# A change to a kernel

A Trainium2 kernel in Tile. Each change is traced through the code before it is run; then its result is given, and at the end why.

## The inputs

From the reference program:

~~~python
D_MODEL = 1024
BATCH = 1
SEQ = 256
DEPTH = 2
N_MIXERS = 2
SB_HEADS = 16
SB_HEAD_DIM = D_MODEL // SB_HEADS
Q_BLOCK = 128
D_RNN = (D_MODEL * 5) // 4
LRU_BLOCKS = 10
LRU_BLOCK_W = D_RNN // LRU_BLOCKS
CONV_W = 4
LRU_C = 8.0
D_FF = ((8 * D_MODEL // 3 + 127) // 128) * 128
N_SUB = 3
MACARON_W = 0.5
EPS = 1e-6
N_SB_LAYERS = (DEPTH + 1) // 2
N_LRU_LAYERS = DEPTH // 2
kernel_name = "hybrid_stickbreak_rglru_macaron_adaln"
_drawn_inputs = setup_inputs
def setup_inputs(seed: int = 0) -> dict:
    key = jax.random.key(seed)
    ks = jax.random.split(key, 24)
    D = D_MODEL
    f32 = jnp.float32
    nrm = lambda k, shape, s: jax.random.normal(k, shape, f32) * s
    x = nrm(ks[0], (BATCH, SEQ, D), 1.0)
    c = nrm(ks[1], (BATCH, D), 1.0)
    mod_w = nrm(ks[2], (DEPTH, D, N_SUB * 3 * D), 0.2 * D ** -0.5)
    mod_b = nrm(ks[3], (DEPTH, N_SUB * 3 * D), 0.05)
    norm_g = 1.0 + nrm(ks[4], (DEPTH, N_SUB, D), 0.02)
    ffn_w_gu = nrm(ks[5], (DEPTH, 2, D, 2 * D_FF), D ** -0.5)
    ffn_w_down = nrm(ks[6], (DEPTH, 2, D_FF, D), D_FF ** -0.5)
    sb_w_qkv = nrm(ks[7], (N_SB_LAYERS, D, 3 * D), D ** -0.5)
    sb_w_o = nrm(ks[8], (N_SB_LAYERS, D, D), D ** -0.5)
    lru_w_in = nrm(ks[9], (N_LRU_LAYERS, D, 2 * D_RNN), D ** -0.5)
    lru_conv_w = nrm(ks[10], (N_LRU_LAYERS, CONV_W, D_RNN), CONV_W ** -0.5)
    lru_conv_b = nrm(ks[11], (N_LRU_LAYERS, D_RNN), 0.02)
    lru_w_r = nrm(ks[12], (N_LRU_LAYERS, LRU_BLOCKS, LRU_BLOCK_W, LRU_BLOCK_W), LRU_BLOCK_W ** -0.5)
    lru_b_r = nrm(ks[13], (N_LRU_LAYERS, D_RNN), 0.1)
    lru_w_i = nrm(ks[14], (N_LRU_LAYERS, LRU_BLOCKS, LRU_BLOCK_W, LRU_BLOCK_W), LRU_BLOCK_W ** -0.5)
    lru_b_i = nrm(ks[15], (N_LRU_LAYERS, D_RNN), 0.1)
    a_c = jax.random.uniform(ks[16], (N_LRU_LAYERS, D_RNN), f32, 0.9, 0.999)
    a0 = a_c ** (1.0 / LRU_C)
    lru_lambda = jnp.log(a0) - jnp.log1p(-a0)
    lru_w_out = nrm(ks[17], (N_LRU_LAYERS, D_RNN, D), D_RNN ** -0.5)
    final_norm_g = 1.0 + nrm(ks[18], (D,), 0.02)
    return {"x": x, "c": c, "mod_w": mod_w, "mod_b": mod_b, "norm_g": norm_g,
            "ffn_w_gu": ffn_w_gu, "ffn_w_down": ffn_w_down,
            "sb_w_qkv": sb_w_qkv, "sb_w_o": sb_w_o,
            "lru_w_in": lru_w_in, "lru_conv_w": lru_conv_w, "lru_conv_b": lru_conv_b,
            "lru_w_r": lru_w_r, "lru_b_r": lru_b_r, "lru_w_i": lru_w_i, "lru_b_i": lru_b_i,
            "lru_lambda": lru_lambda, "lru_w_out": lru_w_out, "final_norm_g": final_norm_g}
def setup_inputs(seed=0):
    import zlib
    import numpy as np
    out = dict(_drawn_inputs(seed))
    spreads = {}
    factors = {'lru_b_r': 8.0, 'lru_b_i': 3.405, 'final_norm_g': 2.909}
    for name, (base, spread) in spreads.items():
        noise = np.random.default_rng([zlib.crc32(name.encode()), seed]).standard_normal(out[name].shape)
        drawn = base * np.exp(spread * noise) if base else spread * noise
        out[name] = __import__('jax').numpy.asarray(drawn.astype(out[name].dtype))
    for name, factor in factors.items():
        out[name] = (out[name] * factor).astype(out[name].dtype)
    return out
~~~

## The kernel

This version passes the check below. Parts that the changes do not touch are left out, as marked.

~~~python
from contextlib import ExitStack
import concourse.bass as bass
import concourse.tile as tile
from concourse import mybir
from concourse._compat import with_exitstack
F32 = mybir.dt.float32
F32R = mybir.dt.float32r
BF16 = mybir.dt.bfloat16
AF = mybir.ActivationFunctionType
ALU = mybir.AluOpType
# ... lines 11 to 17 stand in the diff
NF = DFF // P
DR = 1280
NR = DR // P
NB = NR // 2
S = 384
# ... lines 23 to 26 left out
CH = 2048
# ... lines 28 to 30 left out
OFF_MB = OFF_NG + 6 * KD
OFF_FG = OFF_MB + 2 * 9 * KD
OFF_CW = OFF_FG + KD
OFF_CB = OFF_CW + 4 * NR
OFF_BR = OFF_CB + NR
OFF_BI = OFF_BR + NR
OFF_LAM = OFF_BI + NR
NPAR = OFF_LAM + NR
# ... lines 39 to 47 left out
CELL = P
class Space:
    def __init__(self, name, cells, view, prev=()):
        self.name, self.cells, self.view, self.prev = name, cells, view, prev
        self.queue, self.head, self.live = [], 0, 0
# ... lines 53 to 55 left out
    def fit(self, n):
        best = None
        for a in range(self.cells - n + 1):
            part = self.free[a : a + n]
# ... lines 60 to 67 left out
class Buf:
    def __init__(self, space=None, n=1, ap=None, name=""):
        self.space, self.n, self.fixed, self.name = space, n, ap, name
        self.at, self.uses, self.hist, self.all = None, 0, {}, []
    def __call__(self):
        return self.fixed if self.fixed is not None else self.space.view(self.at, self.n)
# ... lines 74 to 78 left out
class Program:
# ... lines 80 to 82 left out
    def op(self, eng, cost, fn, r=(), w=(), after=(), table=None):
        o = Op()
        o.eng, o.cost, o.fn, o.table = eng, cost, fn, table
# ... lines 86 to 90 left out
        for acc, write in ((r, False), (w, True)):
# ... lines 92 to 132 left out
    def schedule(self):
# ... lines 134 to 149 left out
        table = None
        order = []
# ... lines 152 to 166 left out
        while len(order) < len(ops):
# ... lines 168 to 190 left out
            t, _, o = best
            cand[o.eng].remove(o)
            if o.table is not None and o.table != table:
                t = max(t, free["ACT"] + TABLE_NS)
                table = o.table
            o.start, o.end = t, t + o.cost
            free[o.eng] = o.end
            for b in o.allocs:
                sp = b.space
# ... lines 200 to 204 left out
            for b in o.bufs:
                b.uses -= 1
                if b.uses == 0 and b.space is not None:
                    sp = b.space
# ... lines 209 to 214 left out
                else:
                    b.rel = max(getattr(b, "rel", 0.0), o.end + 120.0)
            for s, data in o.succ:
                s.left -= 1
                s.ready = max(s.ready, o.end + self.lag(o, s, data))
                if not s.left:
                    cand[s.eng].append(s)
            order.append(o)
        return sorted(order, key=lambda o: o.start)
def c_act(n, psum=False, ptr=0):
    return (51.0 if psum else 93.0) + 0.8333 * n + 93.0 * ptr
# ... lines 226 to 232 stand in the diff
def trunk(ctx, tc, xT, cb, par, modw, gu0, gu, wdn, qk, wv, wo, win, wri, wout, out):
    nc = tc.nc
    act, dve, pe, pool, sp = nc.scalar, nc.vector, nc.tensor, nc.gpsimd, nc.sync
    ctx.enter_context(tc.manual_schedule())
    pr = Program()
    const = ctx.enter_context(tc.tile_pool(name="const", bufs=1))
    psum = ctx.enter_context(tc.tile_pool(name="ps", bufs=1, space=PSUM))
    def f32(ap):
        return ap.bitcast(F32)
    def ring(name, n, cols, dt=F32, pl=const):
        tiles = [pl.tile([P, cols], dt, tag=f"{name}{i}", name=f"{name}{i}") for i in range(n)]
        return Space(name, n, lambda at, _: tiles[at]), tiles
    banks, _ = ring("bank", 8, 512, pl=psum)
    banks.exclusive = True
    rawr, _ = ring("raw", 3, CH)
# ... lines 248 to 261 stand in the diff
    def new_phase(r_cells, f_cells):
        k = len(phases)
        prev = phases[-1]["spaces"] if phases else ()
        ph = {"size": (r_cells, f_cells)}
        def view(which):
            def v(at, n):
                enter(k)
                return phase["tiles"][which][:, at * CELL : (at + n) * CELL]
            return v
        ph["spaces"] = tuple(
            Space(f"ph{k}{n}", c, view(i), prev) for i, (n, c) in enumerate((("r", r_cells), ("f", f_cells))))
        phases.append(ph)
        return ph["spaces"]
    def enter(k):
# ... lines 276 to 281 left out
        pl = st.enter_context(tc.tile_pool(name=f"ph{k}", bufs=1, reuse_waits="tile"))
        tiles = []
        for n, c, dt in zip("rf", phases[k]["size"], (F32R, F32)):
            tiles.append(pl.tile([P, c * CELL], dt, name=f"arena{n}{k}") if c else None)
        phase.update(tiles=tiles, stack=st, now=k)
    def fixed(name, cols, dt=F32):
        return const.tile([P, cols], dt, tag=name, name=name)
    x = [Buf(ap=fixed(f"x{d}", T)) for d in range(KD)]
    cact = Buf(ap=fixed("cact", D))
    pars = Buf(ap=fixed("pars", NPAR))
    eps_t = fixed("eps", 1)
# ... lines 293 to 303 stand in the diff
        pool.memset(t[:, 0:4], 0.0)
    tri = fixed("tri", P, F32R)
# ... lines 306 to 312 stand in the diff
    psp = Buf(ap=fixed("psp", NR))
    def col(off, n=1):
        return pars()[:, off : off + n]
    def dma(dst, src, n, w):
        return pr.op("DMA", c_dma(n), lambda: sp.dma_start(dst(), src), w=w)
    def A(o, i, f, n, r, w, table=None, psum=False, ptr=0, after=(), **kw):
        def fn():
            act.activation(o(), i(), f, **{k: (v() if callable(v) else v) for k, v in kw.items()})
        return pr.op("ACT", c_act(n, psum, ptr), fn, r, w, after, table)
    def V(fn, n, r, w, cost=None):
        return pr.op("DVE", cost or c_dve(n), fn, r, w)
    def load(src, n, name):
        raw = Buf(rawr, name=f"raw_{name}")
        dma(lambda: raw()[:, :n], src, n, [raw])
        res = []
        for a in range(0, n, HALF):
            m = min(n - a, HALF)
            h, lo = Buf(whr, name=f"wh_{name}"), Buf(wlr, name=f"wl_{name}")
            def fh(h=h, a=a, m=m):
                act.activation(h()[:, :m], raw()[:, a : a + m], AF.Copy)
            def fl(h=h, lo=lo, a=a, m=m):
                dve.tensor_tensor(lo()[:, :m], raw()[:, a : a + m], f32(h()[:, :m]), ALU.subtract)
            pr.op("ACT", c_act(m), fh, [raw], [h])
            V(fl, m, [raw, h], [lo])
            res.append((h, lo))
        return res
    class Acc:
        def __init__(self, name):
            self.b = Buf(banks, name=name)
            self.started = False
        def group(self, part, o, w, wc, xs, xc, stop, parts=(None,), passes=(0, 1, 2)):
            b = self.b
            start = not self.started
            self.started = True
            wh, wl = w
            xh, xl = xs
            def fn():
                seq = ((wh, xh), (wh, xl), (wl, xh))
                for n, i in enumerate(passes):
                    u, v = seq[i]
                    pe.matmul(o(b()), wc(u()), xc(v()), start=start and n == 0, stop=stop and n == len(passes) - 1,
                              skip_group_check=True)
            n = xs_n[0]
            rd = [wh, wl] + [(t, q) for t in (xh, xl) for q in parts]
            if not start:
                rd.append((b, "start"))
            wr = [(b, part)] + ([(b, "start")] if start else [])
            return pr.op("PE", c_mm(n, len(passes)), fn, rd, wr)
    xs_n = [T]
# ... lines 362 to 370 stand in the diff
        if key not in mraw:
            mraw[key] = Buf(ap=fixed(f"mr{l}{s}{w}", KD))
            mfin[key] = Buf(ap=fixed(f"mf{l}{s}{w}", KD))
        m = mraw[key]
# ... lines 375 to 382 stand in the diff
        rr = [(m, t) for t in range(t0, t0 + n)]
        ww = [(f, t) for t in range(t0, t0 + n)]
        mi = lambda: m()[:, t0 : t0 + n]
        fo = lambda: f()[:, t0 : t0 + n]
        if w == 0:
            V(lambda: dve.tensor_tensor(fo(), mi(), col(b, n), ALU.add), n, rr + [pars], ww)
            return
        V(lambda: dve.tensor_tensor(mi(), mi(), col(b, n), ALU.add), n, rr + [pars], rr)
        if w == 1:
            g = OFF_NG + (l * 3 + s) * KD + t0
            V(lambda: dve.scalar_tensor_tensor(fo(), mi(), 1.0, col(g, n), ALU.add, ALU.mult), n, rr + [pars], ww)
        else:
            wt = MAC if s != 1 else 1.0
            V(lambda: dve.tensor_scalar(fo(), mi(), 1.0, wt, ALU.add, ALU.mult), n, rr, ww)
    def mods(l, s, ws):
        for w in ws:
# ... lines 399 to 512 stand in the diff
        V(lambda: dve.tensor_tensor(y[1](), a(), f32(y[0]()), ALU.subtract), n, [a, y[0]], [y[1]])
    def ffn(l, s, nxt, hook):
# ... lines 515 to 559 stand in the diff
        V(lambda: dve.tensor_scalar(nlam(), col(OFF_LAM, NR), -1.0, 0.0, ALU.mult, ALU.max), NR, [pars], [nlam])
# ... lines 561 to 567 stand in the diff
        def v_mm(fp, tb):
# ... lines 569 to 575 stand in the diff
                acc.started = True
# ... lines 577 to 585 stand in the diff
            b = acc.b
            y = Buf(R, 4, name=f"vh{fp}"), Buf(R, 4, name=f"vl{fp}")
            rd = [(b, 0), (b, 1)]
            A(y[0], b, AF.Copy, 512, rd, [y[0]], psum=True)
# ... lines 590 to 684 stand in the diff
        def tail(c):
            hook(8 + c)
            if c == 0:
                values(6)
                sums(7)
# ... lines 690 to 706 stand in the diff
            for tap in range(1, 4):
                V(lambda tap=tap: dve.scalar_tensor_tensor(c(), xb()[:, 1 + tap : 1 + tap + T],
                                                           col(OFF_CW + tap * NR + n), c(), ALU.mult, ALU.add), T,
                  [xb, pars, c], [c])
            y = Buf(R, 2, name=f"ch{n}"), Buf(R, 2, name=f"cl{n}")
            split(y, c, T)
            return y
        def gates(n, y):
            acc = Acc(f"ri{n}")
# ... lines 716 to 719 left out
            for g in range(2):
                c0 = (n % 4) * 256 + g * P
                group(acc, (g, 0), lambda b, g=g: b[:, g * T : (g + 1) * T], w[0],
                      lambda u, c0=c0: u[:, c0 : c0 + P], y, lambda v: v, T, True)
            b = acc.b
            r = rr[n] = Buf(F, 2, name=f"r{n}")
            i = Buf(sgr)
            sig.append(A(r, lambda: b()[:, :T], AF.Sigmoid, T, [(b, (0, 0)), pars], [r], table="sig", psum=True, ptr=1,
                         bias=lambda: col(OFF_BR + n)))
            sig.append(A(i, lambda: b()[:, T:], AF.Sigmoid, T, [(b, (1, 0)), pars], [i], table="sig", psum=True, ptr=1,
                         bias=lambda: col(OFF_BI + n)))
            t = th[n] = Buf(F, 2, name=f"th{n}")
# ... lines 732 to 762 stand in the diff
        for n in range(NR):
            r, t = rr[n], th[n]
            exps.append(A(r, r, AF.Exp, T, [r, nsp], [r], table="exp", ptr=1, scale=lambda n=n: nsp()[:, n : n + 1],
                          after=sig))
            q = Buf(ar)
            A(q, r, AF.Square, T, [r], [q])
            V(lambda q=q, t=t: dve.scalar_tensor_tensor(t(), q(), 1.0, t(), ALU.add, ALU.mult), T, [q, t], [t])
        for n in range(NR):
            r, t, c = rr[n], th[n], xc[n]
            sqs.append(A(t, t, AF.Sqrt, T, [t], [t], table="sqrt", after=exps))
            V(lambda c=c, t=t: dve.tensor_tensor(c(), c(), t(), ALU.mult), T, [c, t], [c])
            V(lambda c=c, t=t, r=r: dve.tensor_tensor_scan(t(), r(), c(), 0.0, ALU.mult, ALU.add), T, [c, r], [t])
        for n in range(NR):
            g, t = gt[n], th[n]
            A(g, g, AF.Gelu_apprx_tanh, T, [g], [g], table="gelu", after=sqs)
            a = Buf(ar)
            V(lambda a=a, g=g, t=t: dve.tensor_tensor(a(), t(), g(), ALU.mult), T, [t, g], [a])
            y = Buf(R, 2, name=f"yh{n}"), Buf(R, 2, name=f"yl{n}")
# ... lines 781 to 806 stand in the diff
        1: [(i, (0, 2, 1), i) for i in range(KD)] + [(i + 4, (0, 2, 0), i) for i in range(KD)],
        2: [(i, (0, 2, 2), i) for i in range(KD)] + [(4 + 2 * i, (1, 0, 1), i) for i in range(KD)]
        + [(6 + 2 * i, (1, 0, 0), i) for i in range(KD)] + [(8 + 2 * i, (1, 0, 2), i) for i in range(KD)]
# ... lines 810 to 814 left out
    def hook(ph):
        left = sorted(plan[ph], key=lambda e: e[0])
        def fn(pos):
            while left and left[0][0] <= pos:
                _, key, t = left.pop(0)
                mod_tile(*key, t)
                if t == KD - 1:
                    mod_final(*key)
        return fn
    ffn(0, 0, (0, 1), hook(0))
    attention(0, 1, (0, 2), hook(1))
    ffn(0, 2, (1, 0), hook(2))
# ... lines 827 to 832 stand in the diff
    load_after, now, last = {}, None, None
    for o in acts:
        if o.table is None:
            continue
        if o.table != now:
            load_after.setdefault(last, []).append(o.table)
            now = o.table
# ... lines 840 to 847 left out
def _layout(i):
    import numpy as np
    def cols(v):
# ... lines 851 to 859 left out
    gu = i["ffn_w_gu"].reshape(4, KD, P, 2, NF, P)
# ... lines 861 to 874 left out
def kernel(**inputs):
# ... lines 876 to 881 left out
    for name in _INS:
        a = laid[name]
        arrays[f"in_{name}"] = a
        args.append(nc.dram_tensor(f"in_{name}", a.shape, mybir.dt.from_np(a.dtype), kind="ExternalInput").ap())
    args.append(nc.dram_tensor("out_0", (P, KD, T), F32, kind="ExternalOutput").ap())
# ... lines 887 to 891 left out
~~~

## The check

Each version is built for the chip and then run in the instruction-level simulator with its race detector on. The run must end, and the outputs must be finite and agree with the reference within bounds. A version can fail by a data race, a semaphore race, a deadlock, NaN or inf, wrong values, a read of memory that it has not written, or a refusal by the build. The simulator fills memory that was never written with NaN and refuses most reads of bytes that still belong to an earlier tile. Tile gives a tile its slot at its first write; tiles of one tag take their slots in the order in which the code first writes them, while other ready work may be reordered; a deadlock over slots is found when the kernel is built.

## Change 1, to the kernel above

~~~diff
--- before.py
+++ after.py
@@ -11,7 +11,7 @@
 PSUM = bass.MemoryType.PSUM
 P = 128
 T = 256
-TH = 128
+TX = T + 2
 D = 1024
 KD = D // P
 DFF = 2816
@@ -226,7 +226,7 @@
 def c_dve(n):
     return 68.0 + 1.042 * n
 def c_mm(n, passes=3):
-    return passes * (n / 2.4 + 2.6)
+    return passes * (max(n, 256) / 2.4 + 2.5)
 def c_dma(n):
     return n * P * 4 / 360.0 + 20.0
 @with_exitstack
@@ -248,14 +248,15 @@
     modr, _ = ring("rawm", 3, D)
     whr, _ = ring("wh", 7, HALF, F32R)
     wlr, _ = ring("wl", 7, HALF, F32R)
-    hxr, _ = ring("hx", 16, T, F32R)
-    sqr, _ = ring("sq", 4, TH)
-    ssqr, _ = ring("ssq", 3, TH)
-    rmsr, _ = ring("rms", 2, TH)
-    rstr, _ = ring("rst", 3, TH)
-    hpr, _ = ring("hpre", 4, TH)
+    hxr, _ = ring("hx", 20, TX, F32R)
+    sqr, _ = ring("sq", 2, T)
+    ssqr, _ = ring("ssq", 2, T)
+    rmsr, _ = ring("rms", 1, T)
+    rstr, _ = ring("rst", 1, T)
+    hpr, _ = ring("hpre", 3, T)
+    bcr, _ = ring("bc", 2, 2)
     sgr, _ = ring("sg", 3, T)
-    ar, _ = ring("a", 3, T)
+    ar, at = ring("a", 3, T)
     xbr, xbt = ring("xb", 2, T + 4)
     phase = {"tiles": None, "stack": None, "now": -1}
     phases = []
@@ -293,11 +294,11 @@
     pool.memset(eps_t, EPS)
     ones = fixed("ones", P)
     pool.memset(ones, 1.0)
-    tri32 = fixed("tri32", P)
+    tri32 = at[0][:, :P]
     pool.affine_select(tri32, ones, [[-1, P]], ALU.is_ge, 0.0, base=0, channel_multiplier=1)
     mask = fixed("mask", S)
     pool.memset(mask, 0.0)
-    for o in (0, 256):
+    for o in (0, T):
         pool.affine_select(mask[:, o : o + P], mask[:, o : o + P], [[1, P]], ALU.is_gt, NEG,
                            base=0, channel_multiplier=-1)
     for t in xbt:
@@ -306,7 +307,6 @@
     dve.tensor_copy(tri, tri32)
     one_r = fixed("one_r", P, F32R)
     dve.tensor_copy(one_r, ones)
-    junk = fixed("junk", D, BF16)
     lam = Buf(ap=fixed("lam", NR))
     nlam = Buf(ap=fixed("nlam", NR))
     nsp = Buf(ap=fixed("nsp", NR))
@@ -362,9 +362,6 @@
     def group(acc, part, o, w, wc, xs, xc, n, stop, parts=(None,)):
         xs_n[0] = n
         return acc.group(part, o, w, wc, xs, xc, stop, parts)
-    ALLC = slice(None)
-    def hs(h):
-        return slice(h * TH, (h + 1) * TH)
     mraw, mfin = {}, {}
     def mod_tile(l, s, w, t):
         key = (l, s, w)
@@ -375,8 +372,8 @@
         raw = Buf(modr)
         dma(raw, modw[l, (s * 3 + w) * KD + t], D, [raw])
         def fn():
-            dve.scalar_tensor_tensor(junk, raw(), 1.0, cact(), ALU.mult, ALU.mult, accum_out=m()[:, t : t + 1])
-        V(fn, D, [raw, cact], [(m, t)])
+            dve.scalar_tensor_tensor(raw(), raw(), 1.0, cact(), ALU.mult, ALU.mult, accum_out=m()[:, t : t + 1])
+        V(fn, D, [raw, cact], [raw, (m, t)])
     def mod_final(l, s, w, t0=0, n=KD):
         m, f = mraw[l, s, w], mfin[l, s, w]
         b = OFF_MB + (l * 9 + s * 3 + w) * KD + t0
@@ -399,114 +396,114 @@
             for t in range(KD):
                 mod_tile(l, s, w, t)
             mod_final(l, s, w)
-    ssq, hcur = {}, {}
-    def add_square(gen, d, h):
-        xi = lambda: x[d]()[:, hs(h)]
+    ssq, hcur, gcur = {}, {}, {}
+    def add_square(gen, d):
         if d == 0:
-            q = ssq[gen, h] = Buf(ssqr)
-            A(q, xi, AF.Square, TH, [(x[d], h)], [q])
+            q = ssq[gen] = Buf(ssqr)
+            A(q, x[d], AF.Square, T, [x[d]], [q])
             return
         q = Buf(sqr)
-        A(q, xi, AF.Square, TH, [(x[d], h)], [q])
+        A(q, x[d], AF.Square, T, [x[d]], [q])
         if d < KD - 1:
-            a = ssq[gen, h]
-            V(lambda: dve.tensor_tensor(a(), a(), q(), ALU.add), TH, [q, a], [a])
+            a = ssq[gen]
+            V(lambda: dve.tensor_tensor(a(), a(), q(), ALU.add), T, [q, a], [a])
         else:
-            ssq[gen, h] = (ssq[gen, h], q)
-    def rstd(gen, h):
-        a, q = ssq.pop((gen, h))
+            ssq[gen] = (ssq[gen], q)
+    def rstd(gen):
+        a, q = ssq.pop(gen)
         b = Buf(banks)
-        pr.op("PE", c_mm(TH, 4), lambda: pe.matmul(b()[:, :TH], ones, a(), start=True, stop=False), [a], [b])
-        pr.op("PE", c_mm(TH, 4), lambda: pe.matmul(b()[:, :TH], ones, q(), start=False, stop=True), [q, b], [b])
+        pr.op("PE", c_mm(T, 4), lambda: pe.matmul(b()[:, :T], ones, a(), start=True, stop=False), [a], [b])
+        pr.op("PE", c_mm(T, 4), lambda: pe.matmul(b()[:, :T], ones, q(), start=False, stop=True), [q, b], [b])
         r = Buf(rmsr)
-        A(r, lambda: b()[:, :TH], AF.Sqrt, TH, [b], [r], table="sqrt", psum=True, ptr=1, bias=eps_t, scale=1.0 / D)
+        A(r, lambda: b()[:, :T], AF.Sqrt, T, [b], [r], table="sqrt", psum=True, ptr=1, bias=eps_t, scale=1.0 / D)
         o = Buf(rstr)
-        V(lambda: dve.reciprocal(o(), r()), TH, [r], [o], cost=70 + 6.27 * TH)
+        V(lambda: dve.reciprocal(o(), r()), T, [r], [o], cost=70 + 6.27 * T)
         return o
-    def h_tiles(gen):
-        hcur[gen] = [(Buf(hxr), Buf(hxr)) for _ in range(KD)]
-        return hcur[gen]
-    def norm_chunk(gen, d, h, q):
-        l, s = gen
-        hp = Buf(hpr)
-        gs, sh = mfin[l, s, 1], mfin[l, s, 0]
-        hh, hl = hcur[gen][d]
+    def scaled(gen, d):
+        gs, sh = mfin[gen + (1,)], mfin[gen + (0,)]
+        hi, lo = Buf(hxr), Buf(hxr)
+        gcur.setdefault(gen, []).append((hi, lo))
         c = slice(d, d + 1)
-        V(lambda: dve.scalar_tensor_tensor(hp(), x[d]()[:, hs(h)], gs()[:, c], q(), ALU.mult, ALU.mult), TH,
-          [(x[d], h), (gs, d), q], [hp])
-        A(lambda: hh()[:, hs(h)], hp, AF.Identity, TH, [hp, (sh, d)], [(hh, h)], ptr=1, bias=lambda: sh()[:, c])
-        V(lambda: dve.scalar_tensor_tensor(hl()[:, hs(h)], hp(), sh()[:, c], f32(hh()[:, hs(h)]), ALU.add,
-                                           ALU.subtract), TH, [hp, (sh, d), (hh, h)], [(hl, h)])
-    def norm_half(gen, h):
-        q = rstd(gen, h)
-        if gen not in hcur:
-            h_tiles(gen)
+        shc = lambda: sh()[:, c].to_broadcast([P, 2])
+        A(lambda: hi()[:, T:], shc, AF.Copy, 2, [(sh, d)], [(hi, 1)])
+        V(lambda: dve.tensor_tensor(lo()[:, T:], shc(), f32(hi()[:, T:]), ALU.subtract), 2, [(sh, d), (hi, 1)], [(lo, 1)])
+        A(lambda: hi()[:, :T], x[d], AF.Copy, T, [x[d], (gs, d)], [(hi, 0)], ptr=1, scale=lambda: gs()[:, c])
+        V(lambda: dve.scalar_tensor_tensor(lo()[:, :T], x[d](), gs()[:, c], f32(hi()[:, :T]), ALU.mult, ALU.subtract), T,
+          [x[d], (gs, d), (hi, 0)], [(lo, 0)])
+    def norm_chunk(gen, d, q):
+        gs, sh = mfin[gen + (1,)], mfin[gen + (0,)]
+        hp, hi, lo = Buf(hpr), Buf(hxr), Buf(hxr)
+        hcur.setdefault(gen, []).append((hi, lo))
+        c = slice(d, d + 1)
+        V(lambda: dve.scalar_tensor_tensor(hp(), x[d](), gs()[:, c], q(), ALU.mult, ALU.mult), T, [x[d], (gs, d), q], [hp])
+        A(lambda: hi()[:, :T], hp, AF.Identity, T, [hp, (sh, d)], [hi], ptr=1, bias=lambda: sh()[:, c])
+        V(lambda: dve.scalar_tensor_tensor(lo()[:, :T], hp(), sh()[:, c], f32(hi()[:, :T]), ALU.add, ALU.subtract), T,
+          [hp, (sh, d), hi], [lo])
+    def norm(gen, q):
         for d in range(KD):
-            norm_chunk(gen, d, h, q)
+            norm_chunk(gen, d, q)
     def down(l, s, nxt, srcs, ys, nlast, hook=None):
-        accs = [Acc(f"acc_{l}_{s}_{i}") for i in range(4)]
+        accs = [Acc(f"acc_{l}_{s}_{i}") for i in range(5)]
+        place = [(accs[d // 2], d % 2) for d in range(7)] + [(accs[4], 0)]
         gate = mfin[l, s, 2]
         n = len(srcs)
         ws = []
-        def residual(d, h, b, part, cols):
-            c = ALLC if h is None else hs(h)
-            xs = [(x[d], q) for q in ((0, 1) if h is None else (h,))]
+        def step(d, k):
+            acc, j = place[d]
+            group(acc, j, lambda b: b[:, j * T : (j + 1) * T], ws[k], lambda u: u[:, d * P : (d + 1) * P], ys(k),
+                  lambda v: v[:, :T], T, k == 2 * n - 1)
+        def residual(d):
+            acc, j = place[d]
             def fn():
-                o = x[d]()[:, c]
-                dve.scalar_tensor_tensor(o, b()[:, cols], gate()[:, d : d + 1], o, ALU.mult, ALU.add)
-            V(fn, cols.stop - cols.start, [(b, part), (gate, d)] + xs, xs)
+                dve.scalar_tensor_tensor(x[d](), acc.b()[:, j * T : (j + 1) * T], gate()[:, d : d + 1], x[d](), ALU.mult,
+                                         ALU.add)
+            V(fn, T, [(acc.b, j), (gate, d), x[d]], [x[d]])
+            add_square(nxt, d)
+            if nxt != "end":
+                scaled(nxt, d)
         for c in range(n):
             ws += load(srcs[c], CH, f"dn_{l}_{s}_{c}")
             if hook is not None:
                 hook(c)
-            if c >= n - nlast:
-                continue
-            for d in range(KD):
-                i, j = divmod(d, 2)
-                for k in (2 * c, 2 * c + 1):
-                    group(accs[i], (j, 0), lambda b, j=j: b[:, j * T : (j + 1) * T], ws[k],
-                          lambda u, d=d: u[:, d * P : (d + 1) * P], ys(k), lambda v: v, T, k == 2 * (n - nlast) - 1)
-                if j == 1 and c == n - nlast - 1:
-                    for d2 in (d - 1, d):
-                        residual(d2, None, accs[i].b, (d2 % 2, 0), slice((d2 % 2) * T, (d2 % 2 + 1) * T))
-        for h in range(2):
-            for i in range(KD // 2):
-                acc = Acc(f"acc2_{l}_{s}_{h}_{i}")
-                b = acc.b
-                for j in range(2):
-                    d = 2 * i + j
-                    for k in range(2 * (n - nlast), 2 * n):
-                        group(acc, (j, 0), lambda b, j=j: b[:, j * TH : (j + 1) * TH], ws[k],
-                              lambda u, d=d: u[:, d * P : (d + 1) * P], ys(k), lambda v, h=h: v[:, hs(h)], TH,
-                              k == 2 * n - 1)
-                for j in range(2):
-                    residual(2 * i + j, h, b, (j, 0), slice(j * TH, (j + 1) * TH))
-                    add_square(nxt, 2 * i + j, h)
-            if nxt == "end":
-                final_half(h)
-            else:
-                norm_half(nxt, h)
-    def up(accs, regions, ws, hx_, halves):
-        if halves:
-            order = [(i, h) for h in range(2) for i in range(len(accs))]
-        else:
-            order = [(i, None) for i in range(len(accs))]
-        for i, h in order:
-            for k in range(KD):
-                for g in range(regions):
-                    c0 = (k % 4) * 256 + g * P
-                    n = T if h is None else TH
-                    a = g * T + (h or 0) * TH
-                    group(accs[i], (g, h or 0) if halves else (g, 0), lambda b, a=a, n=n: b[:, a : a + n], ws[i][k // 4],
-                          lambda u, c0=c0: u[:, c0 : c0 + P], hx_[k],
-                          (lambda v: v) if h is None else (lambda v, h=h: v[:, hs(h)]), n, k == KD - 1,
-                          parts=(0, 1) if h is None else (h,))
-    def swiglu_tile(acc, y, halves):
+            if c < n - nlast:
+                for d in range(KD):
+                    for k in (2 * c, 2 * c + 1):
+                        step(d, k)
+        for ds in ((0, 1), (2, 3), (4, 5), (6,), (7,)):
+            for d in ds:
+                for k in range(2 * (n - nlast), 2 * n):
+                    step(d, k)
+            for d in ds:
+                residual(d)
+    def up(acc, ws, hx_):
+        for k in range(KD):
+            for g in range(2):
+                c0 = (k % 4) * 256 + g * P
+                group(acc, (g, 0), lambda b, g=g: b[:, g * T : (g + 1) * T], ws[k // 4],
+                      lambda u, c0=c0: u[:, c0 : c0 + P], hx_[k], lambda v: v[:, :T], T, k == KD - 1)
+    def up_first(gen, ws):
+        accs = [Acc(f"first_{gen}_{g}") for g in range(2)]
+        gx = gcur.pop(gen)
+        for k in range(KD):
+            for g in range(2):
+                c0 = (k % 4) * 256 + g * P
+                group(accs[g], 0, lambda b: b[:, :TX], ws[k // 4], lambda u, c0=c0: u[:, c0 : c0 + P], gx[k],
+                      lambda v: v, TX, k == KD - 1, parts=(0, 1))
+        q = rstd(gen)
+        col2 = Buf(bcr)
+        def evict(g):
+            b, t = accs[g].b, Buf(hpr)
+            V(lambda: dve.tensor_copy(col2()[:, g : g + 1], b()[:, T : T + 1]), 1, [b], [(col2, g)])
+            V(lambda: dve.tensor_tensor(t(), b()[:, :T], q(), ALU.mult), T, [b, q], [t])
+            return t, (col2, g), lambda: col2()[:, g : g + 1]
+        ts = [evict(g) for g in range(2)]
+        norm(gen, q)
+        return ts
+    def swiglu_tile(acc, y):
         b = acc.b
         sg, a = Buf(sgr), Buf(ar)
-        pa = lambda g: [(b, (g, h)) for h in range(2 if halves else 1)]
-        A(sg, lambda: b()[:, :T], AF.Silu, T, pa(0), [sg], table="silu", psum=True)
-        V(lambda: dve.tensor_tensor(a(), b()[:, T:], sg(), ALU.mult), T, pa(1) + [sg], [a])
+        A(sg, lambda: b()[:, :T], AF.Silu, T, [(b, (0, 0))], [sg], table="silu", psum=True)
+        V(lambda: dve.tensor_tensor(a(), b()[:, T:], sg(), ALU.mult), T, [(b, (1, 0)), sg], [a])
         split(y, a, T)
     def split(y, a, n):
         A(y[0], a, AF.Copy, n, [a], [y[0]])
@@ -515,45 +512,42 @@
         j = 2 * l + (s == 2)
         R, F = new_phase(2 * NF * 2, 0)
         ys = []
-        f0 = 0
+        def tile_out():
+            ys.append((Buf(R, 2), Buf(R, 2)))
+            return ys[-1]
         if j == 0:
             f0 = SQ
             accs = [Acc(f"g0_{f}") for f in range(SQ)]
-            q = [rstd((0, 0), h) for h in range(2)]
-            hx_ = h_tiles((0, 0))
+            q = rstd((0, 0))
             for k in range(KD):
                 for w in (1, 0):
                     mod_tile(0, 0, w, k)
                     mod_final(0, 0, w, k, 1)
-                for h in range(2):
-                    norm_chunk((0, 0), k, h, q[h])
+                norm_chunk((0, 0), k, q)
                 ws = load(gu0[k], CH, f"gu0_{k}")
                 for f in range(SQ):
                     for g in range(2):
                         c0 = ((f % 4) * 2 + g) * P
                         group(accs[f], (g, 0), lambda b, g=g: b[:, g * T : (g + 1) * T], ws[f // 4],
-                              lambda u, c0=c0: u[:, c0 : c0 + P], hx_[k], lambda v: v, T, k == KD - 1, parts=(0, 1))
+                              lambda u, c0=c0: u[:, c0 : c0 + P], hcur[0, 0][k], lambda v: v[:, :T], T, k == KD - 1)
             for f in range(SQ):
-                y = Buf(R, 2, name=f"ah{f}"), Buf(R, 2, name=f"al{f}")
-                swiglu_tile(accs[f], y, False)
-                ys.append(y)
-        hx_ = hcur[l, s]
-        f = f0
-        while f < NF:
+                swiglu_tile(accs[f], tile_out())
+        else:
+            f0 = 1
+            (g, gr, gc), (u, ur, uc) = up_first((l, s), load(gu[j, 0], CH, f"gu_{j}_0"))
+            sg, a = Buf(sgr), Buf(ar)
+            A(sg, g, AF.Silu, T, [g, gr], [sg], table="silu", ptr=1, bias=gc)
+            V(lambda: dve.scalar_tensor_tensor(a(), u(), uc(), sg(), ALU.add, ALU.mult), T, [u, ur, sg], [a])
+            split(tile_out(), a, T)
+        for f in range(f0, NF):
             hook(f)
-            m = 2 if f == 0 else 1
-            accs = [Acc(f"g_{j}_{f + i}") for i in range(m)]
-            ws = [load(gu[j, f + i], CH, f"gu_{j}_{f + i}") for i in range(m)]
-            up(accs, 2, ws, hx_, m == 2)
-            for i in range(m):
-                y = Buf(R, 2, name=f"ah{f}"), Buf(R, 2, name=f"al{f}")
-                swiglu_tile(accs[i], y, m == 2)
-                ys.append(y)
-            f += m
+            acc = Acc(f"g_{j}_{f}")
+            up(acc, load(gu[j, f], CH, f"gu_{j}_{f}"), hcur[l, s])
+            swiglu_tile(acc, tile_out())
         down(l, s, nxt, [wdn[j, :, 2 * c : 2 * c + 2, :].rearrange("p k d -> p (k d)") for c in range(NF // 2)],
              lambda k: ys[k], 2, lambda c: hook(NF + 2 * c))
     def attention(l, s, nxt, hook):
-        R, F = new_phase(96, 30)
+        R, F = new_phase(88, 30)
         A(lam, lambda: col(OFF_LAM, NR), AF.Abs, NR, [pars], [lam])
         A(lam, lam, AF.Exp, NR, [lam], [lam], table="lnexp", scale=-1.0)
         A(lam, lam, AF.Ln, NR, [lam], [lam], table="lnexp", bias=1.0)
@@ -561,7 +555,6 @@
         V(lambda: dve.tensor_tensor(lam(), lam(), nlam(), ALU.add), NR, [lam, nlam], [lam])
         V(lambda: dve.tensor_scalar(nsp(), lam(), -LRU_C, None, ALU.mult), NR, [lam], [nsp])
         V(lambda: dve.tensor_scalar(psp(), lam(), LRU_C, None, ALU.mult), NR, [lam], [psp])
-        hx_ = hcur[l, s]
         vs, qs, zs, ws_, os_ = {}, {}, {}, {}, {}
         def v_load(fp):
             vs[fp] = (Acc(f"v{fp}"), load(wv[fp], CH, f"v{fp}"))
@@ -569,7 +562,7 @@
             acc, w = vs[fp]
             for k in range(KD):
                 c0 = (k % 4) * 256
-                hh, hl = hx_[k]
+                hh, hl = hcur[l, s][k]
                 wh, wl = w[k // 4]
                 b = acc.b
                 start = not acc.started
@@ -577,9 +570,9 @@
                 def fn(start=start, k=k, hh=hh, hl=hl, wh=wh, wl=wl, c0=c0, b=b):
                     o = b()[:, tb * T : (tb + 1) * T]
                     for n, (u, v) in enumerate(((hh, wh), (hh, wl), (hl, wh))):
-                        pe.matmul(o, u()[:, hs(tb)], v()[:, c0 : c0 + 256], start=start and n == 0,
+                        pe.matmul(o, u()[:, tb * P : (tb + 1) * P], v()[:, c0 : c0 + 256], start=start and n == 0,
                                   stop=k == KD - 1 and n == 2, skip_group_check=True)
-                pr.op("PE", c_mm(T), fn, [wh, wl, (hh, tb), (hl, tb)] + ([] if start else [(b, "start")]),
+                pr.op("PE", c_mm(T), fn, [wh, wl, hh, hl] + ([] if start else [(b, "start")]),
                       [(b, tb)] + ([(b, "start")] if start else []))
         def v_out(fp):
             acc, _ = vs[fp]
@@ -590,95 +583,103 @@
             V(lambda: dve.tensor_tensor(y[1](), b(), f32(y[0]()), ALU.subtract), 512, rd + [y[0]], [y[1]])
             vs[fp] = y
         def q_proj(f):
+            w = load(qk[f], CH, f"qk{f}")
+            y = qs[f] = Buf(R, 4, name=f"qh{f}"), Buf(R, 4, name=f"ql{f}")
+            if f == 0:
+                def put(g, t, rd, c):
+                    cols = slice(g * T, (g + 1) * T)
+                    A(lambda: y[0]()[:, cols], t, AF.Identity, T, [t, rd], [(y[0], g)], ptr=1, bias=c)
+                    V(lambda: dve.scalar_tensor_tensor(y[1]()[:, cols], t(), c(), f32(y[0]()[:, cols]), ALU.add,
+                                                       ALU.subtract), T, [t, rd, (y[0], g)], [(y[1], g)])
+                for g, v in enumerate(up_first((l, s), w)):
+                    put(g, *v)
+                return
             acc = Acc(f"qk{f}")
-            w = load(qk[f], CH, f"qk{f}")
-            up([acc], 2, [w], hx_, False)
+            up(acc, w, hcur[l, s])
             b = acc.b
-            y = Buf(R, 4, name=f"qh{f}"), Buf(R, 4, name=f"ql{f}")
             rd = [(b, (0, 0)), (b, (1, 0))]
             A(y[0], b, AF.Copy, 512, rd, [y[0]], psum=True)
             V(lambda: dve.tensor_tensor(y[1](), b(), f32(y[0]()), ALU.subtract), 512, rd + [y[0]], [y[1]])
-            qs[f] = y
+        W2 = 2 * S
+        BL = (slice(0, T), slice(T, S))
+        def blk(ap, i):
+            return ap.rearrange("p (e s) -> p e s", e=2)[:, :, BL[i]]
+        def late(ap):
+            return ap.rearrange("p (e t) -> p e t", e=2)[:, :, P:]
         def scores(f):
             qh, ql = qs.pop(f)
             z = zs[f] = Buf(F, 6, name=f"z{f}")
-            for e in range(2):
+            def head(e):
                 b = Buf(banks)
                 rows = slice(e * 64, (e + 1) * 64)
-                def fn(b=b, rows=rows):
-                    for o, kc, qc in ((slice(0, T), slice(T, T + P), slice(0, T)),
-                                      (slice(T, S), slice(T + P, 2 * T), slice(P, T))):
+                def fn():
+                    for i, (kc, qc) in enumerate(((slice(T, T + P), slice(0, T)), (slice(T + P, 2 * T), slice(P, T)))):
                         for n, (u, v) in enumerate(((qh, qh), (qh, ql), (ql, qh))):
-                            pe.matmul(b()[:, o], u()[rows, kc], v()[rows, qc], start=n == 0 and o.start == 0,
-                                      stop=n == 2, skip_group_check=True)
-                pr.op("PE", c_mm(T) + c_mm(P), fn, [qh, ql], [b])
-                V(lambda b=b, e=e: dve.scalar_tensor_tensor(z()[:, e * S : (e + 1) * S], b()[:, :S], 0.125, mask,
-                                                            ALU.mult, ALU.add), S, [b], [(z, e)])
+                            pe.matmul(b()[:, BL[i]], u()[rows, kc], v()[rows, qc], start=n == 0 and i == 0, stop=n == 2,
+                                      skip_group_check=True)
+                pr.op("PE", 2 * c_mm(T), fn, [qh, ql], [b])
+                V(lambda: dve.scalar_tensor_tensor(z()[:, e * S : (e + 1) * S], b()[:, :S], 0.125, mask, ALU.mult, ALU.add),
+                  S, [b], [(z, e)])
+            for e in range(2):
+                head(e)
             u = Buf(F, 6, name=f"u{f}")
-            A(u, z, AF.Abs, 2 * S, [z], [u])
-            A(u, u, AF.Exp, 2 * S, [u], [u], table="lnexp", scale=-1.0)
-            A(u, u, AF.Ln, 2 * S, [u], [u], table="lnexp", bias=1.0)
-            V(lambda: dve.scalar_tensor_tensor(u(), z(), 0.0, u(), ALU.max, ALU.add), 2 * S, [z, u], [u])
+            A(u, z, AF.Abs, W2, [z], [u])
+            A(u, u, AF.Exp, W2, [u], [u], table="lnexp", scale=-1.0)
+            A(u, u, AF.Ln, W2, [u], [u], table="lnexp", bias=1.0)
+            V(lambda: dve.scalar_tensor_tensor(u(), z(), 0.0, u(), ALU.max, ALU.add), W2, [z, u], [u])
             y = ws_[f] = Buf(R, 6, name=f"sh{f}"), Buf(R, 6, name=f"sl{f}")
-            split(y, u, 2 * S)
+            split(y, u, W2)
         def sums(f):
-            sh, sl = ws_.pop(f)
+            sp_ = ws_.pop(f)
             z = zs.pop(f)
-            for e in range(2):
+            def block(i):
                 b = Buf(banks)
-                def fn(b=b, e=e):
-                    def mm(o, w, q, c, start=False, stop=True):
-                        pe.matmul(b()[:, o], w, q()[:, e * S + c.start : e * S + c.stop], start=start, stop=stop,
-                                  skip_group_check=True)
-                    mm(slice(0, T), tri, sh, slice(0, T), True, False)
-                    mm(slice(0, T), tri, sl, slice(0, T))
-                    for q in (sh, sl):
-                        mm(slice(T, S), tri, q, slice(T, S))
-                    for q in (sh, sl):
-                        mm(slice(P, T), one_r, q, slice(T, S))
-                pr.op("PE", c_mm(T, 2) + c_mm(P, 4), fn, [sh, sl], [b])
-                V(lambda b=b, e=e: dve.tensor_tensor(z()[:, e * S : (e + 1) * S], z()[:, e * S : (e + 1) * S], b()[:, :S],
-                                                     ALU.subtract), S, [b, (z, e)], [(z, e)])
-            A(z, z, AF.Exp, 2 * S, [z], [z], table="lnexp")
+                n = 2 * (T, P)[i]
+                def fn():
+                    for j, q in enumerate(sp_):
+                        pe.matmul(b()[:, :n], tri, blk(q(), i), start=j == 0, stop=j == 1, skip_group_check=True)
+                    if i == 0:
+                        for q in sp_:
+                            pe.matmul(late(b()), one_r, blk(q(), 1), start=False, stop=True, skip_group_check=True)
+                pr.op("PE", c_mm(512, 2) + c_mm(T, 2) if i == 0 else c_mm(T, 2), fn, list(sp_), [b])
+                V(lambda: dve.tensor_tensor(blk(z(), i), blk(z(), i), b()[:, :n].rearrange("p (e s) -> p e s", e=2),
+                                            ALU.subtract), n, [b, (z, 2 + i)], [(z, 2 + i)])
+            for i in range(2):
+                block(i)
+            A(z, z, AF.Exp, W2, [z], [z], table="lnexp")
             y = os_[f] = Buf(R, 6, name=f"wh{f}"), Buf(R, 6, name=f"wl{f}")
-            split(y, z, 2 * S)
+            split(y, z, W2)
         def values(f):
             wh, wl = os_.pop(f)
             vh, vl = vs[f // 2]
             b = Buf(banks)
-            for e in range(2):
-                def fn(e=e):
-                    for o, tb, c in ((slice(e * T, (e + 1) * T), 0, slice(0, T)),
-                                     (slice(e * T + P, (e + 1) * T), 1, slice(T, S))):
-                        vc = slice(tb * T + (f % 2) * P, tb * T + (f % 2 + 1) * P)
-                        for n, (u, v) in enumerate(((vh, wh), (vh, wl), (vl, wh))):
-                            pe.matmul(b()[:, o], u()[:, vc], v()[:, e * S + c.start : e * S + c.stop],
-                                      start=e == 0 and tb == 0 and n == 0, stop=n == 2, skip_group_check=True)
-                pr.op("PE", c_mm(T) + c_mm(P), fn, [vh, vl, wh, wl] + ([(b, 0)] if e else []), [(b, e)])
+            def fn():
+                for tb in range(2):
+                    vc = slice(tb * T + (f % 2) * P, tb * T + (f % 2 + 1) * P)
+                    o = b() if tb == 0 else late(b())
+                    for i, (u, v) in enumerate(((vh, wh), (vh, wl), (vl, wh))):
+                        pe.matmul(o, u()[:, vc], blk(v(), tb), start=tb == 0 and i == 0, stop=i == 2,
+                                  skip_group_check=True)
+            pr.op("PE", c_mm(512) + c_mm(T), fn, [vh, vl, wh, wl], [b])
             oh, ol = os_[f] = Buf(R, 2, name=f"oh{f}"), Buf(R, 2, name=f"ol{f}")
             for e in range(2):
                 rows = slice(e * 64, (e + 1) * 64)
                 bi = lambda e=e, rows=rows: b()[rows, e * T : (e + 1) * T]
-                A(lambda rows=rows: oh()[rows, :], bi, AF.Copy, T, [(b, e)], [(oh, e)], psum=True)
+                A(lambda rows=rows: oh()[rows, :], bi, AF.Copy, T, [b], [(oh, e)], psum=True)
                 V(lambda rows=rows, bi=bi: dve.tensor_tensor(ol()[rows, :], bi(), f32(oh()[rows, :]), ALU.subtract), T,
-                  [(b, e), (oh, e)], [(ol, e)])
-        for fp in (0, 1):
+                  [b, (oh, e)], [(ol, e)])
+        def v_proj(fp):
             v_load(fp)
-        for tb in range(2):
-            for fp in (0, 1):
+            for tb in range(2):
                 v_mm(fp, tb)
-        for fp in (0, 1):
             v_out(fp)
         for f in range(8):
             hook(f)
             q_proj(f)
             if f >= 2:
                 values(f - 2)
-            if f in (2, 4):
-                v_load(f // 2 + 1)
-                for tb in range(2):
-                    v_mm(f // 2 + 1, tb)
-                v_out(f // 2 + 1)
+            if f in (0, 1, 3, 5):
+                v_proj((f + 1) // 2)
             if f >= 1:
                 sums(f - 1)
             scores(f)
@@ -690,17 +691,14 @@
             if c == 2:
                 values(7)
         down(l, s, nxt, [wo[:, 2 * c : 2 * c + 2, :].rearrange("p k d -> p (k d)") for c in range(4)],
-             lambda k: os_[k], 1, tail)
+             lambda k: os_[k], 2, tail)
     def rglru(l, s, nxt):
-        R, F = new_phase(2 * 16, 2 * 44)
-        hx_ = hcur[l, s]
+        R, F = new_phase(2 * 16, 2 * 43)
         xc, rr, th, gt, sig, wg = {}, {}, {}, {}, [], {}
-        def conv(acc, n, halves):
-            b = acc.b
+        def conv(n, evict):
             e = n % 2
-            pa = [(b, (e, h)) for h in range(2 if halves else 1)]
             xb = Buf(xbr)
-            A(lambda: xb()[:, 4:], lambda: b()[:, e * T : (e + 1) * T], AF.Copy, T, pa, [xb], psum=True)
+            evict(e, xb)
             c = xc[n] = Buf(F, 2, name=f"xc{n}")
             V(lambda: dve.tensor_scalar(c(), xb()[:, 1 : 1 + T], col(OFF_CW + n), col(OFF_CB + n), ALU.mult, ALU.add), T,
               [xb, pars], [c])
@@ -732,31 +730,35 @@
             sig.append(A(t, r, AF.Tanh, T, [r, psp], [t], table="sig", ptr=1, scale=lambda: psp()[:, n : n + 1]))
             c = xc[n]
             V(lambda: dve.tensor_tensor(c(), c(), i(), ALU.mult), T, [c, i], [c])
-        pend = []
-        n2 = 0
-        while n2 < NB:
-            m = 2 if n2 == 0 else 1
-            accs = [Acc(f"xb{n2 + i}") for i in range(m)]
-            ws = [load(win[1, n2 + i], CH, f"xb{n2 + i}") for i in range(m)]
-            up(accs, 2, ws, hx_, m == 2)
-            for n, y in pend:
-                gates(n, y)
-            pend = []
-            for i in range(m):
-                for e in range(2):
-                    n = 2 * (n2 + i) + e
-                    pend.append((n, conv(accs[i], n, m == 2)))
-            n2 += m
+        def xb_proj(n2):
+            w = load(win[1, n2], CH, f"xb{n2}")
+            if n2 == 0:
+                ts = up_first((l, s), w)
+                def evict(e, xb):
+                    t, rd, c = ts[e]
+                    A(lambda: xb()[:, 4:], t, AF.Identity, T, [t, rd], [xb], ptr=1, bias=c)
+            else:
+                acc = Acc(f"xb{n2}")
+                up(acc, w, hcur[l, s])
+                def evict(e, xb):
+                    A(lambda: xb()[:, 4:], lambda: acc.b()[:, e * T : (e + 1) * T], AF.Copy, T, [(acc.b, (e, 0))], [xb],
+                      psum=True)
+            return [(2 * n2 + e, conv(2 * n2 + e, evict)) for e in range(2)]
         def gate_proj(n2):
             acc = Acc(f"gt{n2}")
-            up([acc], 2, [load(win[0, n2], CH, f"gt{n2}")], hx_, False)
+            up(acc, load(win[0, n2], CH, f"gt{n2}"), hcur[l, s])
             b = acc.b
             for e in range(2):
                 g = gt[2 * n2 + e] = Buf(F, 2, name=f"gt{2 * n2 + e}")
                 A(g, lambda e=e: b()[:, e * T : (e + 1) * T], AF.Copy, T, [(b, (e, 0))], [g], psum=True)
-        gate_proj(0)
-        for n, y in pend:
-            gates(n, y)
+        pend = []
+        for n2 in range(NB + 1):
+            nxt_pend = xb_proj(n2) if n2 < NB else []
+            if n2 == NB:
+                gate_proj(0)
+            for n, y in pend:
+                gates(n, y)
+            pend = nxt_pend
         for n2 in range(1, NB):
             gate_proj(n2)
         exps, sqs, ys = [], [], []
@@ -781,26 +783,25 @@
             split(y, a, T)
             ys.append(y)
         down(l, s, nxt, [wout[:, 2 * c : 2 * c + 2, :].rearrange("p k d -> p (k d)") for c in range(NB)],
-             lambda k: ys[k], 1)
-    def final_half(h):
-        q = rstd("end", h)
-        for d0 in (0, 4):
+             lambda k: ys[k], 2)
+    def final():
+        q = rstd("end")
+        def put(d0):
             o = Buf(rawr)
-            for d in range(d0, d0 + 4):
-                V(lambda d=d, d0=d0, o=o: dve.scalar_tensor_tensor(
-                    o()[:, (d - d0) * TH : (d - d0 + 1) * TH], x[d]()[:, hs(h)], col(OFF_FG + d), q(), ALU.mult, ALU.mult),
-                  TH, [(x[d], h), pars, q], [(o, d)])
-            pr.op("DMA", c_dma(4 * TH),
-                  lambda d0=d0, o=o: sp.dma_start(out[:, d0 : d0 + 4, hs(h)], o()[:, : 4 * TH].rearrange("p (d t) -> p d t", d=4)),
-                  [o], [])
+            for d in (d0, d0 + 1):
+                V(lambda d=d: dve.scalar_tensor_tensor(o()[:, (d - d0) * T : (d - d0 + 1) * T], x[d](), col(OFF_FG + d), q(),
+                                                   ALU.mult, ALU.mult), T, [x[d], pars, q], [(o, d)])
+            pr.op("DMA", c_dma(2 * T),
+                  lambda: sp.dma_start(out[:, d0 : d0 + 2, :], o()[:, : 2 * T].rearrange("p (d t) -> p d t", d=2)), [o], [])
+        for d0 in range(0, KD, 2):
+            put(d0)
     dma(cact, cb, D, [cact])
     A(cact, cact, AF.Silu, D, [cact], [cact], table="silu")
     for d in range(KD):
-        dma(x[d], xT[:, d, :], T, [(x[d], 0), (x[d], 1)])
+        dma(x[d], xT[:, d, :], T, [x[d]])
     dma(pars, par, NPAR, [pars])
-    for h in range(2):
-        for d in range(KD):
-            add_square((0, 0), d, h)
+    for d in range(KD):
+        add_square((0, 0), d)
     plan = {
         0: [(SQ + i, (0, 0, 2), i) for i in range(KD)] + [(SQ + 1 + i, (0, 1, 1), i) for i in range(KD)]
         + [(SQ + 2 + i, (0, 1, 0), i) for i in range(KD)] + [(SQ + 8 + 2 * i, (0, 1, 2), i) for i in range(KD)],
@@ -827,6 +828,7 @@
     ffn(1, 0, (1, 1), hook(3))
     rglru(1, 1, (1, 2))
     ffn(1, 2, "end", lambda f: None)
+    final()
     order = pr.schedule()
     trunk.estimate = max(o.end for o in order)
     acts = [o for o in order if o.eng == "ACT"]
~~~

### Trace

1. Hunks in order.
- Constants: `TH` goes, `TX = T + 2` = 258 arrives; `c_mm` is an estimate only.
- Rings: `hx` 20 tiles of 258, `sq` 2, `ssq` 2, `rms` 1, `rst` 1, `hpre` 3 of 256, new `bc` 2 of 2 columns; `at` exposes the `a` tiles.
- `tri32` becomes `at[0][:, :P]`; `junk` goes, and `mod_tile` writes its product over `raw()`.
- The half-token split goes. `scaled`, `up_first`, `norm` and a five-bank `down` arrive.
- Attention: R falls from 96 to 88 cells; `q_proj(0)` uses `up_first`; `sums`, `values` use views over both heads; `v_proj` moves to f = 0, 1, 3, 5; `nlast` is 2.
- `rglru`: F 88 to 86 cells, `xb_proj` with an `evict` callback, `nlast` 2. `final` replaces `final_half`; x is tracked whole.

2. Space per partition. `hx` 16·1024 = 16384 becomes 20·1032 = 20640 (+4256); `ssq` +512; `rst` 1536 to 1024 (−512); `hpre` 2048 to 3072 (+1024); `bc` +16; `tri32` −512; `junk` −2048. Sum +2736 bytes. Arenas follow each other: the largest was 126 cells of 512 bytes, now 118 for both attention and `rglru`, so −4096. The net is −1360, and rounding 1032 up to 1056 adds only 480. Space closes.

3. `tri32` in ring `a`. Who overwrites it before the copy? Pool writes it, `dve.tensor_copy(tri, tri32)` reads it, and later `Buf(ar)` writers touch the same tile object after that read in code, so they are ordered as an ordinary write after read. `mod_tile` now lists `raw` in both r and w; the output names exactly the elements of its input, with equal dtype, and nobody else reads `raw` afterwards.

4. Algebra of `up_first`. `scaled` fills columns 0..255 with x·gs and columns 256..257 with sh, each split as hi plus lo. Projection gives W'(x·gs) in 0..255 and W'sh in 256. `evict` multiplies by `q` and copies column 256 into `col2`. The sum W'(x·gs)·q + W'sh equals the projection of x·gs·q + sh, because `q` depends on the token alone. The consumers add the bias: Silu with `bias=gc`, then `scalar_tensor_tensor(a(), u(), uc(), sg(), ALU.add, ALU.mult)`; `put` with Identity and the lo residue; conv's `evict` with Identity. All three are right.

5. Are all 258 columns written before PE reads? The group takes `parts=(0, 1)`; (hi,0), (hi,1), (lo,0), (lo,1) all have writers. The ordinary norm leaves 256..257 unwritten, but `up` slices `v[:, :T]` and `v_mm` reads at most column 255. The output of 258 fp32 is 1032 bytes, within one 2 KiB bank. Each evict has one PSUM tensor input. ScalarE's per-partition scale and bias are operands the Trainium skill allows.

6. Do `mfin[nxt + (0,)]` and `(1,)` exist when `scaled` is built? Phase 0 ends them at SQ+8 and SQ+9, inside hooks reaching 42. Phase 1 ends `(0,2,0)` at position 11, and `tail(3)` calls `hook(11)` before the residual loop. Phase 2 ends at 18 and 20. Phase 3 is left out. The loop now starts at `hook(1)`, which also drains position 0.

7. Slots of `hx`, in program order. In `down`, the old 16 are finished with, so `scaled` takes 16 for d = 0..7. `up_first` spends them at k = 0..7; only then does `norm` need 16. Four spares allow overlap. An early shift-column op could take a later generation's slot, which matters only if it passes an earlier claim. `Space` has `queue` and `head`; the code applying them is left out, so their exact order cannot be confirmed.

8. Small rings. `hpre`: two evicted tiles stay live across `norm`, leaving one for `hp` in turn; 3 suffice. `rst`: one q lives from `rstd` to the last chunk. `sq`/`ssq`: at d = 7 one tile of each remains. `wh`/`wl`: the last two chunks hold four halves of seven. `xb` holds one row per conv, as before.

9. Banks. `down` holds five; `up_first` two; `rstd` one: eight. In attention, `values(7)` at c = 2 needs one beside five. `place` maps d = 0..5 to pairs, 6 to bank 3 and 7 to bank 4. In bank 0, d = 0 starts and clears the bank's bits; d = 1 reads `(b, "start")`, so it overwrites its clear columns at first and then adds, the behaviour the Trainium skill's PSUM page gives. No second start follows. A residual of d = 0 beside matmuls of d = 1 touches one bank from two engines; Tile orders such pairs.

10. Trips of `down`. For ffn n = 11: c = 0..8 step k = 0..17, the tail does k = 18..21, and stop falls at 21. For attention n = 4: c = 0, 1 use `os_[0..3]`; `values(6)` at c = 0 and `values(7)` at c = 2 precede the tail's k = 4..7. For `rglru` n = 5: k = 0..5, then 6..9.

11. Arena R in attention. After f = 2: v 16, o 4, weights 12, sums 12, i.e. 44. f = 3 peaks at 52 and drops v0. f = 5 peaks at 60, f = 7 at 68, of 88. `v_proj` gives fp 0, 1, 2, 3, and `values(4)` comes at f = 6 after fp 2. Could fragmentation of blocks of 2, 4 and 6 block a claim? Twenty cells stay spare in this order, but the body of `fit` is left out. `rglru`: F needs 20·4 = 80 of 86; R holds 8 of the y pairs, and k = 0, 1 are released by c = 0 before pairs 8 and 9 are required.

12. `sums`. The view with e = 2, s = 384 cut at 0:256 gives 2·256 = 512 moving columns; `tri` writes the bank with start at j = 0. `late` is columns 128..255 and 384..511, to which `one_r` adds block 1 with start False. Block 1 goes to its own bank, 256 columns. That matches the old P:T addition for each head. The output is flat while the moving operand has three dims; element counts agree at 512 and 256. Whether the builder insists on equal rank is not shown.

13. Does `(z, 2 + i)` miss the writes `(z, e)`? The subtraction needs the matmul, which needs the split of u, which needs u's whole-z read, which needs both heads. The later Exp touches z whole. Ordered.

14. `values`: tb = 0 starts over 512 columns, tb = 1 adds on `late`, the queries 128..255 of each head. Evictions read rows 0..63 of columns 0..255 and rows 64..127 of 256..511. `scores` keeps its old columns and its single start.

15. `xb_proj`: n2 = 0 evicts through ACT from `ts[e]`; n2 = 1..4 read `(acc.b, (e, 0))`, the written part. At n2 = 5 `gate_proj(0)` precedes the last gates. `final` writes two 256-column pieces per raw tile and DMAs 512, d0 = 0, 2, 4, 6: all of out. No printed line still uses `hs`, `ALLC` or `TH`.

16. No fault was found. The riskiest new access is the 258-column read of `hx`, closed by the write of `hi()[:, T:]` and `lo()[:, T:]` with `parts=(0, 1)`. Remaining doubt ranks build acceptance of the mixed-rank matmuls and `rearrange` on a bank tile first, then a stall in the scheduler's allocation. The forecast is a pass.

Verdict before the run: it passes the check (chance of passing: 80 in 100).

### Result

The version passed the check.

## Why change 1 passed

A near version failed with a data race:

~~~text
PsumBankConflict: PSUM bank conflict (core 0): PE WRITE(bank0_63) and the earlier PE WRITE(bank0_63) both use PSUM bank 0, partitions 0-31, and nothing orders them: the earlier instruction is PE instruction #1645 and engine PE is only synchronized with PE instructions through #1636. PSUM collision: two Tensor Engine matmuls from different row tiles (stationary operands at SBUF partitions 0 and 64, tiling mode 64x128) write the same PSUM bank quadrant (partitions 0-127 and 0-127) without ordering. The PE array runs different row tiles of one tiling mode concurrently; on trn2 this is NRT error 1004 (PSUM_COLLISION) at 4 or more fp32 columns per matmul and silently wrong sums at 1-2 columns.
[cut]
~~~

From that version to this one (the hunks that bear on the fault; 2 others are left out):

~~~diff
--- before.py
+++ after.py
@@ -297,7 +297,7 @@
     tri32 = at[0][:, :P]
     pool.affine_select(tri32, ones, [[-1, P]], ALU.is_ge, 0.0, base=0, channel_multiplier=1)
-    mask = fixed("mask", 2 * S)
+    mask = fixed("mask", S)
     pool.memset(mask, 0.0)
-    for o in (0, T, 2 * T, 2 * T + P):
+    for o in (0, T):
         pool.affine_select(mask[:, o : o + P], mask[:, o : o + P], [[1, P]], ALU.is_gt, NEG,
                            base=0, channel_multiplier=-1)
@@ -602,24 +602,25 @@
             V(lambda: dve.tensor_tensor(y[1](), b(), f32(y[0]()), ALU.subtract), 512, rd + [y[0]], [y[1]])
         W2 = 2 * S
-        B0, B1 = slice(0, 2 * T), slice(2 * T, W2)
-        def two(ap, o, step, n):
-            return ap[:, o : o + 2 * step].rearrange("p (e t) -> p e t", e=2)[:, :, step - n :]
+        BL = (slice(0, T), slice(T, S))
+        def blk(ap, i):
+            return ap.rearrange("p (e s) -> p e s", e=2)[:, :, BL[i]]
+        def late(ap):
+            return ap.rearrange("p (e t) -> p e t", e=2)[:, :, P:]
         def scores(f):
             qh, ql = qs.pop(f)
             z = zs[f] = Buf(F, 6, name=f"z{f}")
-            for blk, cols in enumerate((B0, B1)):
+            def head(e):
                 b = Buf(banks)
-                n = cols.stop - cols.start
-                def fn(b=b, blk=blk):
-                    w = T - blk * P
-                    for e in range(2):
-                        rows = slice(e * 64, (e + 1) * 64)
-                        kc, qc = slice(T + blk * P, T + (blk + 1) * P), slice(blk * P, T)
-                        for i, (u, v) in enumerate(((qh, qh), (qh, ql), (ql, qh))):
-                            pe.matmul(b()[:, e * w : (e + 1) * w], u()[rows, kc], v()[rows, qc],
-                                      start=i == 0 and e == 0, stop=i == 2, skip_group_check=True)
+                rows = slice(e * 64, (e + 1) * 64)
+                def fn():
+                    for i, (kc, qc) in enumerate(((slice(T, T + P), slice(0, T)), (slice(T + P, 2 * T), slice(P, T)))):
+                        for n, (u, v) in enumerate(((qh, qh), (qh, ql), (ql, qh))):
+                            pe.matmul(b()[:, BL[i]], u()[rows, kc], v()[rows, qc], start=n == 0 and i == 0, stop=n == 2,
+                                      skip_group_check=True)
                 pr.op("PE", 2 * c_mm(T), fn, [qh, ql], [b])
-                V(lambda b=b, cols=cols, n=n: dve.scalar_tensor_tensor(z()[:, cols], b()[:, :n], 0.125, mask[:, cols],
-                                                                       ALU.mult, ALU.add), n, [b], [(z, blk)])
+                V(lambda: dve.scalar_tensor_tensor(z()[:, e * S : (e + 1) * S], b()[:, :S], 0.125, mask, ALU.mult, ALU.add),
+                  S, [b], [(z, e)])
+            for e in range(2):
+                head(e)
             u = Buf(F, 6, name=f"u{f}")
             A(u, z, AF.Abs, W2, [z], [u])
~~~

The easiest place to break is `scores`. The heads read `rows = slice(e * 64, (e + 1) * 64)`, so their stationary operands start at SBUF partitions 0 and 64, two row tiles of the PE array.

The near version looped `for e in range(2)` inside one `fn` and wrote both heads to `b()[:, e * w : (e + 1) * w]` of one `b`. Disjoint columns do not help. The message gives the rule (row tiles of one mode run concurrently and may not write one bank quadrant unordered), and the Trainium skill's PSUM page says the same and gives error 1004. The message prints partitions 0 and 64 in mode 64x128. Only `scores` slices rows this way among the printed matmuls, so it is the likely pair.

Here `head(e)` takes its own `b = Buf(banks)`. Its six matmuls share one row tile, and `start=n == 0 and i == 0` clears bits for that head alone. If head 1 later gets head 0's bank, head 0's DVE read of `b()[:, :S]` stands between them: it follows head 0's matmuls and must precede the new write. The mask returns to width `S` because each eviction covers one head. The kernel before the change also had one bank per head.

The trace in hindsight. The forecast was right, but no step decided the real risk. Step 14 closes `scores` with "keeps its old columns and its single start" and never asks which row tiles share a bank; step 16 puts the greatest risk on the `hx` read instead. The space sum (+2736, −4096, net −1360) and the R peaks of 52, 60 and 68 recount correctly when releases precede dependent claims. Steps 7 and 11 rested on left-out allocation lines, and step 12 left the mixed-rank operands open. The pass settles that the build accepts those operands and that this schedule neither stalls nor races in the simulator. It settles nothing about the chip.

To carry over. When matmuls with 64-row operands at partitions 0 and 64 are regrouped, check that the two row tiles never write one PSUM bank quadrant without something ordering them, even at disjoint columns.
